# A change to a kernel

A Trainium2 kernel in raw Bass for eight cores. Each change is traced through the code before it is run; then its result is given, and at the end why.

## The inputs

From the reference program:

~~~python
D_MODEL = 1024
BATCH = 1
SEQ = 1024
DEPTH = 2
CHUNK = 64
N_A_LAYERS = DEPTH // 2
N_B_LAYERS = DEPTH - N_A_LAYERS
POOL_WINDOWS = (2, 4, 8, 16)
N_POOL_GROUPS = len(POOL_WINDOWS)
POOL_GROUP_DIM = D_MODEL // N_POOL_GROUPS
HEAD_DIM = 64
N_HEADS = D_MODEL // HEAD_DIM
N_KV_HEADS = 4
GROUP = N_HEADS // N_KV_HEADS
WINDOW = 128
WINDOW_CHUNKS = WINDOW // CHUNK
BAND = WINDOW_CHUNKS * CHUNK
N_BUCKETS = 32
MAX_DISTANCE = 128
D_FF = 4 * D_MODEL
EPS = 1e-6
NEG_INF = -1e30
kernel_name = "yoco_pool_swa_sink_hybrid"
_drawn_inputs = setup_inputs
def setup_inputs(seed: int = 0) -> dict:
    key = jax.random.key(seed)
    ks = jax.random.split(key, 17)
    f32 = jnp.float32
    nrm = lambda k, shp, sc: jax.random.normal(k, shp, f32) * sc
    qd = N_HEADS * HEAD_DIM
    kvd = 2 * N_KV_HEADS * HEAD_DIM
    return {
        "x": nrm(ks[0], (BATCH, SEQ, D_MODEL), 1.0),
        "norm_mix_g": 1.0 + nrm(ks[1], (DEPTH, D_MODEL), 0.02),
        "norm_mlp_g": 1.0 + nrm(ks[2], (DEPTH, D_MODEL), 0.02),
        "pool_w": nrm(ks[3], (N_A_LAYERS, N_POOL_GROUPS, POOL_GROUP_DIM, POOL_GROUP_DIM), POOL_GROUP_DIM ** -0.5),
        "pool_scale": 1.0 + nrm(ks[4], (N_A_LAYERS, D_MODEL), 0.02),
        "norm_kv_g": 1.0 + nrm(ks[5], (D_MODEL,), 0.02),
        "w_kv": nrm(ks[6], (D_MODEL, kvd), D_MODEL ** -0.5),
        "b_kv": nrm(ks[7], (kvd,), 0.02),
        "w_q": nrm(ks[8], (N_B_LAYERS, D_MODEL, qd), D_MODEL ** -0.5),
        "b_q": nrm(ks[9], (N_B_LAYERS, qd), 0.02),
        "sinks": nrm(ks[10], (N_B_LAYERS, N_HEADS), 1.0),
        "rel_bias": nrm(ks[11], (N_BUCKETS, N_HEADS), 0.5),
        "w_o": nrm(ks[12], (N_B_LAYERS, qd, D_MODEL), qd ** -0.5),
        "b_o": nrm(ks[13], (N_B_LAYERS, D_MODEL), 0.02),
        "w_up": nrm(ks[14], (DEPTH, D_MODEL, D_FF), D_MODEL ** -0.5),
        "w_down": nrm(ks[15], (DEPTH, D_FF, D_MODEL), D_FF ** -0.5),
        "norm_f_g": 1.0 + nrm(ks[16], (D_MODEL,), 0.02),
    }
def setup_inputs(seed=0):
    import zlib
    import numpy as np
    out = dict(_drawn_inputs(seed))
    spreads = {}
    factors = {'norm_mix_g': 3.763,
     'pool_scale': 3.856,
     'norm_kv_g': 26.237,
     'b_kv': 116.383,
     'b_q': 8.0,
     'sinks': 64.0,
     'b_o': 112.192,
     'norm_f_g': 23.167,
     'norm_mlp_g': 5.879,
     'rel_bias': 3.649}
    for name, (base, spread) in spreads.items():
        noise = np.random.default_rng([zlib.crc32(name.encode()), seed]).standard_normal(out[name].shape)
        drawn = base * np.exp(spread * noise) if base else spread * noise
        out[name] = __import__('jax').numpy.asarray(drawn.astype(out[name].dtype))
    for name, factor in factors.items():
        out[name] = (out[name] * factor).astype(out[name].dtype)
    return out
~~~

## The kernel

This version passes the check below. Parts that the changes do not touch are left out, as marked.

~~~python
from contextlib import ExitStack
import concourse.bass as bass
import numpy as np
from concourse import mybir
F32 = mybir.dt.float32
F32R = mybir.dt.float32r
ALU = mybir.AluOpType
ACT = mybir.ActivationFunctionType
AX = mybir.AxisListType
P = 128
CORES = 8
SEQ, D, D_FF = 1024, 1024, 4096
DC = D // P
FC = D_FF // P
CHUNK, HEAD_DIM, N_HEADS, N_KV, GROUP = 64, 64, 16, 4, 4
BAND = 2 * CHUNK
KV_D = N_KV * HEAD_DIM
WINDOWS = (2, 4, 8, 16)
GROUP_DIM = D // len(WINDOWS)
N_BUCKETS, MAX_DISTANCE = 32, 128
N_DIAG = 192
EPS = 1e-6
NEG_INF = -1e30
TOK = SEQ // CORES
HALO = CHUNK
L0 = HALO + TOK
LOOK = max(WINDOWS)
OUT_T = L0 // 2
IN_T = OUT_T + LOOK
HB = 512
PIECE = 1024
RAW = 10
SPLIT = 9
UP0 = 0
DOWN0 = UP0 + FC
K0 = DOWN0 + FC
Q0 = K0 + 1
K1 = Q0 + DC // 2
Q1 = K1 + 1
V = Q1 + DC // 2
O = V + 2
UP1 = O + DC
DOWN1 = UP1 + FC
PIECES = DOWN1 + FC
LAST = (slice(0, HB), slice(HB, HB + HB // 2), slice(HB + HB // 2, D))
FINAL = (slice(0, 640), slice(640, D))
WARM_UP, WARM_N = 2, 384
G_MIX0, G_MLP0, G_KV, G_MIX1, G_MLP1, POOL_SCALE = (DC * i for i in range(6))
SINK = 6 * DC
B_K = SINK + N_HEADS // 2
B_Q = B_K + 2
B_O = B_Q + DC
MASK = B_O + DC
N_COLS = MASK + 1
def split_behind(pair):
    def first(i):
        return UP0 + 2 * i + min(SPLIT, SPLIT - 4 + i // 3)
    return range(first(pair), first(pair + 1))
def t5_diagonals():
    n = 127 - np.arange(N_DIAG - 1)
    half = N_BUCKETS // 2
    ret = (n < 0).astype(np.int32) * half
    n = np.abs(n)
    max_exact = half // 2
    large = max_exact + (np.log(np.maximum(n, 1) / max_exact)
                         / np.log(MAX_DISTANCE / max_exact) * (half - max_exact)).astype(np.int32)
    ret = ret + np.where(n < max_exact, n, np.minimum(large, half - 1))
    one_hot = np.zeros((N_BUCKETS, N_DIAG), np.float32)
    one_hot[ret, np.arange(N_DIAG - 1)] = 1.0
    return one_hot
def pool_bands(core):
    bands = np.zeros((IN_T, 2, len(WINDOWS), OUT_T), np.float32)
    i, o = np.arange(IN_T)[:, None], np.arange(OUT_T)[None, :]
    lag = o + LOOK - i
    for tile in range(2):
        pos = TOK * core - HALO + OUT_T * tile + o
        for g, w in enumerate(WINDOWS):
            count = np.where(pos >= 0, np.minimum(pos + 1, w), w).astype(np.float32)
            bands[:, tile, g] = ((lag >= 0) & (lag < w)) / count - (lag == 0)
    return bands
def trunk(nc, x_tok, bands_in_ap, cols_in, pool_w_in, weights, b_v, norm_f_g, rel_bias,
          one_hot_in, ident_in, out):
    ctx = ExitStack()
    with ctx:
        def sb(name, shape, dt=F32):
            return ctx.enter_context(nc.sbuf_tensor(name, shape, dt))
        def sem(name):
            return ctx.enter_context(nc.semaphore(name))
        raw = sb("raw", [P, RAW, PIECE])
        split = sb("split", [P, SPLIT, 2, PIECE], F32R)
        hT = sb("hT", [P, DC, L0])
        h = sb("h", [P, D])
        acts = sb("acts", [P, DC, 2 * L0], F32R)
        q_acts = sb("q_acts", [P, DC, 2 * TOK], F32R)
        tmp_a, tmp_s = sb("tmp_a", [P, 2, HB]), sb("tmp_s", [P, 2, HB])
        squares = sb("squares", [P, 2, L0])
        square_sum = sb("square_sum", [P, L0])
        inv_var0 = sb("inv_var0", [P, L0])
        var1, rstd1 = sb("var1", [P, 2]), sb("rstd1", [P, 2])
        neg_half = sb("neg_half", [P, 2])
        bias = sb("bias", [P, N_HEADS // 2, BAND])
        cols = sb("cols", [P, N_COLS])
        zeros = acts[:, :, :].rearrange("p c n -> p (c n)")[:, 0:WARM_N].bitcast(F32)
        ident, mean_ones = sb("ident", [P, P]), sb("mean_ones", [P, P])
        x_sumsq, x_var, x_rstd = sb("x_sumsq", [P, 2]), sb("x_var", [P, 2]), sb("x_rstd", [P, 2])
        mean3, inv_var3 = sb("mean3", [P, 2]), sb("inv_var3", [P, 2])
        mean4, var4, rstd4 = sb("mean4", [P, 3]), sb("var4", [P, 1]), sb("rstd4", [P, 1])
        neg_max, denom, inv_denom = (sb(n, [P, 4, 4]) for n in ("neg_max", "denom", "inv_denom"))
        with ExitStack() as pooling:
            def sb_pool(name, shape, dt=F32):
                return pooling.enter_context(nc.sbuf_tensor(name, shape, dt))
            sb_pool("behind", [P, FC // 3, 2 * L0])
            x = sb_pool("x", [IN_T, 2, D])
            pool_w = sb_pool("pool_w", [P, 2 * len(WINDOWS), GROUP_DIM])
            bands = sb_pool("bands", [IN_T, 2, len(WINDOWS) * OUT_T])
            bands_r = sb_pool("bands_r", [IN_T, 2, len(WINDOWS) * OUT_T])
            diff = sb_pool("diff", [P, DC, L0])
            one_hot = sb_pool("one_hot", [N_BUCKETS, N_DIAG])
            rel = sb_pool("rel", [N_BUCKETS, N_HEADS])
            diag = sb_pool("diag", [N_HEADS, N_DIAG])
        with ExitStack() as attention:
            def sb_attn(name, shape, dt=F32):
                return attention.enter_context(nc.sbuf_tensor(name, shape, dt))
            kT = sb_attn("kT", [P, 2, L0])
            v = sb_attn("v", [P, 2, KV_D])
# ... lines 126 to 128 left out
            probsT = sb_attn("probsT", [P, 2, 4 * P])
            o_acts = sb_attn("o_acts", [P, DC, 2 * TOK], F32R)
        with ExitStack() as layer1:
            def sb_layer1(name, shape, dt=F32):
                return layer1.enter_context(nc.sbuf_tensor(name, shape, dt))
            sq1 = sb_layer1("sq1", [P, FC, 2 * TOK], F32R)
            gf_row, bv_row = sb_layer1("gf_row", [P, D]), sb_layer1("bv_row", [P, KV_D])
            bias_first = sb_layer1("bias_first", [P, N_HEADS // 2, CHUNK])
        sq0 = sb("sq0", [P, FC, 2 * L0], F32R)
        acts1 = acts[:, :, :].rearrange("p c n -> p (c n)")[:, 0:DC * 2 * TOK].rearrange(
            "p (c n) -> p c n", n=2 * TOK)
        gained = tmp_s[:, :, :].rearrange("p a b -> p (a b)")
        x_squares = tmp_s[:, :, :].rearrange("p a b -> p (a b)")
        h3_squares = bias[:, :, :].rearrange("p (a h) b -> p a (h b)", a=2)
        banks = ctx.enter_context(nc.psum_tensor("banks", [P, 8, HB], F32))
        bank = [banks[:, i, :] for i in range(8)]
        DIAG = bank[1]
        X_T = 4
        DIFF = 0
        MEAN0, MEAN1, RSTD1 = bank[0], bank[0], bank[0]
        KEYS = 4
        Q_OUT = (bank[6], bank[7])
        H_T, VALUES = 0, 2
        Q_T = (bank[1], bank[6])
        PROBS_T = bank[6]
        PV = (bank[7], bank[3], bank[4], bank[5])
        O_OUT = 2
        H3_T = 4
        DOWN_OUT = (banks[:, 2, :], banks[:, 3, 0:HB // 2], banks[:, 7, 0:HB // 2])
        def pool_bank(c):
            return (4 + c) % 8
        def up0_banks(pair):
            return (4, 6, 2)[pair % 3]
        def down0_bank(d):
            return d % 4
        def score_banks(a):
            return (4, 0)[a % 2]
        def up1_bank(b):
            return 4 + (b - 1) % 3 if b else 0
        def sqT_bank(b):
            return 1 - b % 2
        diag_dram = nc.dram_tensor("diag_dram", [N_HEADS, CHUNK, N_DIAG], F32, kind="Internal").ap()
        x_in = [sem(f"x_in{t}") for t in range(2)]
        bands_in = [sem(f"bands_in{t}") for t in range(2)]
        cols_in_sem, pool_w_in_sem, xT_full, xT_copied = (
            sem(n) for n in ("cols_in", "pool_w_in", "xT_full", "xT_copied"))
        rel_in, ident_in_sem, bv_in, gf_in = (sem(n) for n in ("rel_in", "ident_in", "bv_in", "gf_in"))
        raw_in = [sem(f"raw_in{i}") for i in range(RAW // 2)]
        w_hi, w_lo = sem("w_hi"), sem("w_lo")
        multiplied = sem("multiplied")
        zeros_set, consts_set, x_squared, x_var_done, x_rstd_done = (
            sem(n) for n in ("zeros_set", "consts_set", "x_squared", "x_var_done", "x_rstd_done"))
        bands_scaled, diff_full, diff_act, diff_dve = (
            sem(n) for n in ("bands_scaled", "diff_full", "diff_act", "diff_dve"))
        pool_full, h1_done, a_hi, a_lo = (sem(n) for n in ("pool_full", "h1_done", "a_hi", "a_lo"))
        h1_squared, h1_summed, mean0_full, var0_done = (
            sem(n) for n in ("h1_squared", "h1_summed", "mean0_full", "var0_done"))
        diag_full, diag_copied, diag_out, bias_in = (
            sem(n) for n in ("diag_full", "diag_copied", "diag_out", "bias_in"))
        up_copied, up_summed, up_squared, up_hi, up_lo = (
            sem(n) for n in ("up_copied", "up_summed", "up_squared", "up_hi", "up_lo"))
        down_copied, down_summed, h2_done, kvq_hi, kvq_lo = (
            sem(n) for n in ("down_copied", "down_summed", "h2_done", "kvq_hi", "kvq_lo"))
        h2_squared, h2_summed, h2_biased, mean1_full, var1_done, rstd1_done, rstd1_full = (
            sem(n) for n in ("h2_squared", "h2_summed", "h2_biased", "mean1_full", "var1_done", "rstd1_done",
                             "rstd1_full"))
        k_copied, k_summed, k_scaled, k_out, v_full, v_out = (
            sem(n) for n in ("k_copied", "k_summed", "k_scaled", "k_out", "v_full", "v_out"))
        q_out = [sem(f"q_out{half}") for half in range(2)]
        hT_full, h2_out, qT_full, qT_out = (sem(n) for n in ("hT_full", "h2_out", "qT_full", "qT_out"))
        sinks_set, scores_full, logits_done, exp_done, probs_done = (
            sem(n) for n in ("sinks_set", "scores_full", "logits_done", "exp_done", "probs_done"))
        pT_full, pT_copied, pv_full, o_hi, o_lo = (
            sem(n) for n in ("pT_full", "pT_copied", "pv_full", "o_hi", "o_lo"))
        o_full, h3_done, h3_squared, h3T_full, h3_hi, h3_lo = (
            sem(n) for n in ("o_full", "h3_done", "h3_squared", "h3T_full", "h3_hi", "h3_lo"))
        relu_done, sq_done, sqT_full, sq_hi, sq_lo = (
            sem(n) for n in ("relu_done", "sq_done", "sqT_full", "sq_hi", "sq_lo"))
        down_full, h4_done, h4_squared, h4_gained, mean4_summed, var4_done, rstd4_done = (
            sem(n) for n in ("down_full", "h4_done", "h4_squared", "h4_gained", "mean4_summed", "var4_done",
                             "rstd4_done"))
        final_done = [sem(f"final_done{e}") for e in range(len(FINAL))]
        out_done = sem("out_done")
        dve_step = sem("dve_step")
        block = ctx.enter_context(nc.Block())
        @block.sync
        def _(sp):
            sp.dma_start(x[:, 0, :], x_tok[0]).then_inc(x_in[0], 16)
            sp.dma_start(ident[:, :], ident_in).then_inc(ident_in_sem, 16)
            sp.dma_start(x[:, 1, :], x_tok[1]).then_inc(x_in[1], 16)
            for t in range(2):
                sp.dma_start(bands[:, t, :], bands_in_ap[t]).then_inc(bands_in[t], 16)
            sp.dma_start(cols[:, :], cols_in).then_inc(cols_in_sem, 16)
            sp.dma_start(pool_w[:, :, :], pool_w_in).then_inc(pool_w_in_sem, 16)
            for j in range(PIECES // 2):
                slot = j % (RAW // 2)
                if 2 * j >= RAW:
                    sp.wait_ge(w_lo, 2 * j + 2 - RAW)
                sp.dma_start(raw[:, 2 * slot:2 * slot + 2, :], weights[j].rearrange(
                    "p (e n) -> p e n", e=2)).then_inc(raw_in[slot], 16)
            for e in (1, 0):
                sp.wait_ge(final_done[e], 1)
                sp.dma_start(out[:, FINAL[e]], h[:, FINAL[e]]).then_inc(out_done, 16)
            sp.wait_ge(out_done, len(FINAL) * 16)
        @block.gpsimd
        def _(pool):
            pool.dma_start(rel[:, :], rel_bias).then_inc(rel_in, 16)
            pool.dma_start(one_hot[:, :], one_hot_in).then_inc(rel_in, 16)
            pool.memset(neg_half[:, :], -0.5)
            pool.memset(mean_ones[:, :], 1.0 / D).then_inc(consts_set, 1)
            pool.wait_ge(consts_set, 1)
            for t in range(2):
                pool.wait_ge(x_squared, t + 1)
                pool.tensor_scalar(x_var[0:IN_T, t:t + 1], x_sumsq[0:IN_T, t:t + 1], 1.0 / D, EPS, ALU.mult,
                                   ALU.add).then_inc(x_var_done, 1)
                pool.wait_ge(x_var_done, t + 1)
                pool.tensor_tensor(x_rstd[0:IN_T, t:t + 1], x_var[0:IN_T, t:t + 1], neg_half[0:IN_T, 0:1],
                                   ALU.pow).then_inc(x_rstd_done, 1)
            pool.wait_ge(diag_copied, 1)
            pool.dma_start(diag_dram, diag[:, :].rearrange("h (a n) -> h a n", a=1).to_broadcast(
                [N_HEADS, CHUNK, N_DIAG])).then_inc(diag_out, 16)
            pool.wait_ge(diag_out, 16)
            for r in range(2):
                skewed = bass.AP(diag_dram.tensor, r * CHUNK * N_DIAG + CHUNK - 1,
                                 [[N_DIAG - 1, CHUNK], [2 * CHUNK * N_DIAG, N_HEADS // 2], [1, BAND]])
                pool.dma_start(bias[CHUNK * r:CHUNK * r + CHUNK, :, :], skewed).then_inc(bias_in, 16)
            pool.wait_ge(multiplied, K0)
            for a in range(4):
                pairs = 4 * (a // 2)
                pool.tensor_copy(probs[:, a, :, BAND], cols[:, SINK + pairs:SINK + pairs + 4]).then_inc(
                    sinks_set, 1)
            pool.dma_start(bv_row[:, :], b_v.partition_broadcast(P)).then_inc(bv_in, 16)
            pool.dma_start(gf_row[:, :], norm_f_g.partition_broadcast(P)).then_inc(gf_in, 16)
            pool.wait_ge(var1_done, 1)
            pool.tensor_tensor(rstd1[:, :], var1[:, :], neg_half[:, :], ALU.pow).then_inc(rstd1_done, 1)
            pool.wait_ge(var4_done, 1)
            pool.tensor_tensor(rstd4[:, :], var4[:, :], neg_half[:, 0:1], ALU.pow).then_inc(rstd4_done, 1)
        @block.scalar
        def _(act):
            def gain(first, c):
                return cols[:, first + c:first + c + 1]
            def split_hi(p):
                if p >= PIECES:
                    return
                if p >= SPLIT:
                    act.wait_ge(multiplied, p - SPLIT + 1)
                j = p // 2
                act.wait_ge(raw_in[j % (RAW // 2)], 16 * (j // (RAW // 2) + 1))
                act.activation(split[:, p % SPLIT, 0, :], raw[:, p % RAW, :], ACT.Copy).then_inc(w_hi, 1)
            for t in range(2):
                act.wait_ge(x_in[t], 16)
                if t:
                    act.wait_ge(x_squared, t)
                act.activation(x_squares[0:IN_T, :], x[:, t, :], ACT.Square,
                               accum_out=x_sumsq[0:IN_T, t:t + 1]).then_inc(x_squared, 1)
            for i in range(4):
                t, k = i // 2, i % 2
                act.wait_ge(xT_full, i + 1)
                x_half = bank[X_T + i][:, 0:4 * IN_T].rearrange("p (c n) -> p c n", n=IN_T)
                act.activation(hT[:, 4 * k:4 * k + 4, t * OUT_T:(t + 1) * OUT_T], x_half[:, :, LOOK:IN_T],
                               ACT.Copy).then_inc(xT_copied, 1)
            act.wait_ge(cols_in_sem, 16)
            for c in (0, 1, 4, 5):
                act.wait_ge(diff_full, 2 * (c // 2) + 2)
                act.activation(diff[:, c, :], banks[:, DIFF + c // 2, (c % 2) * L0:(c % 2 + 1) * L0], ACT.Copy,
                               scale=gain(G_MIX0, c)).then_inc(diff_act, 1)
# ... lines 295 to 301 left out
            def square_h1(c):
                if c >= 2:
                    act.wait_ge(h1_summed, c - 1)
                act.activation(squares[:, c % 2, :], hT[:, c, :], ACT.Square).then_inc(h1_squared, 1)
            for pair in range(FC // 2):
                f = 2 * pair
                b = up0_banks(pair)
                act.wait_ge(multiplied, UP0 + f + 2)
                if pair >= 2:
                    act.wait_ge(up_squared, pair - 1)
                act.activation(tmp_a[:, pair % 2, 0:2 * L0].rearrange("p (a n) -> p a n", a=2),
                               banks[:, b:b + 2, L0:2 * L0], ACT.Copy).then_inc(up_copied, 1)
                early, *late = split_behind(pair)
# ... lines 315 to 327 left out
            def copy_down0(d):
                act.wait_ge(multiplied, DOWN0 + 4 * d + 4)
                if d == 0:
                    act.wait_ge(up_lo, FC // 2)
                if d >= 2:
                    act.wait_ge(h2_done, d - 1)
                act.activation(tmp_a[:, d % 2, 0:L0], bank[down0_bank(d)][:, L0:2 * L0],
                               ACT.Copy).then_inc(down_copied, 1)
            def kvq_high(d):
                act.wait_ge(h2_done, d + 1)
                act.activation(acts[:, d, 0:L0], hT[:, d, :], ACT.Copy, scale=gain(G_KV, d))
                act.activation(q_acts[:, d, 0:TOK], hT[:, d, HALO:L0], ACT.Copy,
                               scale=gain(G_MIX1, d)).then_inc(kvq_hi, 1)
                if d >= 2:
                    act.wait_ge(h2_summed, d - 1)
                act.activation(squares[:, d % 2, :], hT[:, d, :], ACT.Square).then_inc(h2_squared, 1)
            def add_output_bias(d):
                act.wait_ge(kvq_lo, d + 1)
                act.wait_ge(h2_squared, d + 1)
                act.activation(hT[:, d, HALO:L0], hT[:, d, HALO:L0], ACT.Identity,
                               bias=gain(B_O, d)).then_inc(h2_biased, 1)
# ... lines 349 to 369 left out
            for i in range(2):
                act.activation(kT[:, i, :], tmp_s[:, 0, i * L0:(i + 1) * L0], ACT.Identity,
                               bias=cols[:, B_K + i:B_K + i + 1]).then_inc(k_out, 1)
            def copy_qT(i):
                act.wait_ge(qT_full, i + 1)
                for g in range(GROUP):
                    tile = GROUP * i + g
                    last = act.activation(qT[:, i, :, g, :], Q_T[i][:, g * P:(g + 1) * P].rearrange(
                        "p (n t) -> p n t", n=2), ACT.Identity, bias=cols[:, B_Q + tile:B_Q + tile + 1])
                last.then_inc(qT_out, 1)
            def exponentials(a):
                act.wait_ge(logits_done, a + 1)
                for s in range(4):
                    row = probs[:, a, s, 0:BAND + 1]
                    last = act.activation(row, row, ACT.Exp, bias=neg_max[:, a, s:s + 1],
                                          accum_out=denom[:, a, s:s + 1])
                last.then_inc(exp_done, 1)
            def copy_probsT(a):
                act.wait_ge(pT_full, a + 1)
                if a >= 2:
                    act.wait_ge(pv_full, a - 1)
                act.activation(probsT[:, a % 2, :], PROBS_T, ACT.Copy).then_inc(pT_copied, 1)
            def copy_stream(e):
                act.wait_ge(hT_full, e + 1)
                act.activation(h[:, e * HB:(e + 1) * HB], bank[H_T + e], ACT.Copy).then_inc(h2_out, 1)
            def output_high(a):
                i, n = a // 2, a % 2
                act.wait_ge(pv_full, a + 1)
                act.activation(o_acts[:, 4 * i:4 * i + 4, n * CHUNK:(n + 1) * CHUNK],
                               PV[a][:, 0:256].rearrange("p (g t) -> p g t", t=CHUNK),
                               ACT.Copy).then_inc(o_hi, 1)
# ... lines 401 to 427 left out
            def h3_high(c):
                act.wait_ge(h3T_full, c // 2 + 1)
                act.activation(acts1[:, c, 0:TOK], bank[H3_T + c // 2][:, (c % 2) * P:(c % 2 + 1) * P],
                               ACT.Copy, scale=gain(G_MLP1, c)).then_inc(h3_hi, 1)
            def square_h3(half):
                act.activation(h3_squares[:, half, :], h[:, half * HB:(half + 1) * HB], ACT.Square, scale=D ** -0.5,
                               accum_out=mean3[:, half:half + 1]).then_inc(h3_squared, 1)
            for c in range(DC):
                h3_high(c)
            def relu_squared(b):
                act.wait_ge(multiplied, UP1 + 4 * b + 4)
                if b >= 2:
                    act.wait_ge(sqT_full, b - 1)
                act.activation(tmp_a[:, b % 2, :], bank[up1_bank(b)], ACT.Relu).then_inc(relu_done, 1)
                act.wait_ge(relu_done, b + 1)
                act.activation(tmp_s[:, b % 2, :], tmp_a[:, b % 2, :], ACT.Square).then_inc(sq_done, 1)
            def squares_high(b):
                act.wait_ge(sqT_full, b + 1)
                act.activation(sq1[:, 4 * b:4 * b + 4, 0:TOK], bank[sqT_bank(b)].rearrange(
                    "p (a n) -> p a n", a=4), ACT.Copy).then_inc(sq_hi, 1)
# ... lines 448 to 461 left out
            for e, part in enumerate(LAST):
                act.wait_ge(h4_done, e + 1)
                if e:
                    act.wait_ge(h4_squared, e)
                act.activation(tmp_a[:, 0, 0:part.stop - part.start], h[:, part], ACT.Square, scale=D ** -0.5,
                               accum_out=mean4[:, e:e + 1]).then_inc(h4_squared, 1)
            act.wait_ge(rstd4_done, 1)
            act.wait_ge(h4_gained, len(LAST))
            act.activation(h[:, FINAL[1]], gained[:, FINAL[1]], ACT.Copy, scale=rstd4[:, :]).then_inc(
                final_done[1], 1)
        @block.tensor
        def _(pe):
            def part(p, q_, n):
                return split[:, p % SPLIT, q_, :].rearrange("p (c n) -> p c n", n=n)
            pe.wait_ge(zeros_set, 1)
            for _ in range(WARM_UP):
                pe.matmul(bank[0][:, 0:WARM_N], zeros[:, 0:P], zeros[:, :], start=True, stop=True)
            pe.wait_ge(ident_in_sem, 16)
            for t in range(2):
                pe.wait_ge(x_in[t], 16)
                for c in range(DC):
                    mm = pe.transpose(bank[X_T + 2 * t + c // 4][:, (c % 4) * IN_T:(c % 4 + 1) * IN_T],
                                      x[:, t, c * P:(c + 1) * P], ident[0:IN_T, 0:IN_T])
                    if c % 4 == 3:
                        mm.then_inc(xT_full, 1)
            for t in range(2):
                pe.wait_ge(x_in[t], 16)
                pe.wait_ge(bands_scaled, t + 1)
                for c in range(DC):
                    g = c // 2
                    mm = pe.matmul(banks[:, DIFF + g, (c % 2) * L0 + t * OUT_T:(c % 2) * L0 + (t + 1) * OUT_T],
                                   x[:, t, c * P:(c + 1) * P], bands_r[:, t, g * OUT_T:(g + 1) * OUT_T],
                                   start=True, stop=True)
                    if t:
                        mm.then_inc(diff_full, 1)
            pe.wait_ge(pool_w_in_sem, 16)
            for c in range(DC):
                g, m = c // 2, c % 2
                pe.wait_ge((diff_act, diff_dve)[g % 2], 2 * (g // 2) + 2)
# ... lines 501 to 505 left out
                mm.then_inc(pool_full, 1)
            def high_weights(p, dst, moving, chunks=range(8), first=True):
                hi = part(p, 0, P)
                pe.wait_ge(w_hi, p + 1)
                for c in chunks:
                    pe.matmul(dst[:, 0:2 * L0], hi[:, c, :], moving[:, c, :], start=first and c == 0, stop=False)
            def low_weights(p, dst, moving, last=True):
                lo = part(p, 1, P)
                pe.wait_ge(w_lo, p + 1)
                for c in range(8):
                    mm = pe.matmul(dst[:, 0:L0], lo[:, c, :], moving[:, c, 0:L0], start=False,
                                   stop=last and c == 7)
                return mm
# ... lines 519 to 528 left out
            for f in range(4, FC):
                pair = f // 2
                dst = bank[up0_banks(pair) + f % 2]
                if f == 4:
                    pe.wait_ge(h1_done, DC)
                elif f % 2 == 0 and pair >= 3:
                    pe.wait_ge(up_summed, pair - 2)
                high_weights(UP0 + f, dst, acts)
                low_weights(UP0 + f, dst, acts).then_inc(multiplied, 1)
                if f == 7:
                    pe.wait_ge(rel_in, 2 * 16)
                    pe.matmul(DIAG[0:N_HEADS, 0:N_DIAG], rel[:, :], one_hot[:, :], start=True,
                              stop=True).then_inc(diag_full, 1)
                if f == 19:
                    pe.wait_ge(consts_set, 1)
                    pe.wait_ge(h1_summed, DC)
                    pe.matmul(MEAN0[:, 0:L0], mean_ones[:, :], square_sum[:, :], start=True,
                              stop=True).then_inc(mean0_full, 1)
            for d in range(DC):
                for j in range(4):
                    if d == 0:
                        pe.wait_ge(up_lo, 4 * j + 4)
                    if d == 0 and j == 0:
                        pe.wait_ge(var0_done, 1)
                    if j == 0 and d >= 4:
                        pe.wait_ge(down_summed, d - 3)
                    p, squares8 = DOWN0 + 4 * d + j, sq0[:, 8 * j:8 * j + 8, :]
                    high_weights(p, bank[down0_bank(d)], squares8, first=j == 0)
                    low_weights(p, bank[down0_bank(d)], squares8, last=j == 3).then_inc(multiplied, 1)
            def key_chunk(c):
                p = K0 if c < 4 else K1
                hi, lo = part(p, 0, KV_D), part(p, 1, KV_D)
                pe.wait_ge(kvq_lo, c + 1)
                pe.wait_ge(w_lo, p + 1)
                for i in range(2):
                    dst, k_cols = bank[KEYS + i], slice(i * P, (i + 1) * P)
                    pe.matmul(dst[:, 0:2 * L0], hi[:, c % 4, k_cols], acts[:, c, :], start=c == 0, stop=False)
                    mm = pe.matmul(dst[:, 0:L0], lo[:, c % 4, k_cols], acts[:, c, 0:L0], start=False,
                                   stop=c == DC - 1)
                return mm
            def three_passes(dst, x_hi, x_lo, p, w, start, stop):
                pe.wait_ge(w_lo, p + 1)
                pe.matmul(dst, x_hi, split[:, p % SPLIT, 0, w], start=start, stop=False)
                pe.matmul(dst, x_lo, split[:, p % SPLIT, 0, w], start=False, stop=False)
                return pe.matmul(dst, x_hi, split[:, p % SPLIT, 1, w], start=False, stop=stop)
            def query_chunk(half, c):
                pe.wait_ge(kvq_lo, c + 1)
                return three_passes(Q_OUT[half], q_acts[:, c, 0:TOK], q_acts[:, c, TOK:2 * TOK],
                                    (Q0, Q1)[half] + c // 2, slice(c % 2 * HB, (c % 2 + 1) * HB), c == 0,
                                    c == DC - 1)
            def value_chunk(n, c):
                return three_passes(bank[VALUES + n][:, 0:KV_D], acts[:, c, CHUNK * n:CHUNK * n + P],
                                    acts[:, c, L0 + CHUNK * n:L0 + CHUNK * n + P], V + c // 4,
                                    slice(c % 4 * KV_D, (c % 4 + 1) * KV_D), c == 0, c == DC - 1)
# ... lines 583 to 601 left out
            def transpose_queries(half):
                pe.wait_ge(q_out[half], 1)
                for g in range(GROUP):
                    tile = GROUP * half + g
                    mm = pe.transpose(Q_T[half][:, g * P:(g + 1) * P], q[:, tile * P:(tile + 1) * P], ident[:, :])
                mm.then_inc(qT_full, 1)
# ... lines 608 to 624 left out
            def transpose_probs(a):
                pe.wait_ge(probs_done, a + 1)
                if a == 0:
                    pe.wait_ge(qT_out, 2)
                else:
                    pe.wait_ge(pT_copied, a)
                for s in range(4):
                    mm = pe.transpose(PROBS_T[:, s * P:(s + 1) * P], probs[:, a, s, 0:BAND], ident[:, :])
                mm.then_inc(pT_full, 1)
            def weighted_values(a):
# ... lines 635 to 642 left out
                for s in range(2):
                    k = 2 * i + s
                    mm = pe.matmul(PV[a][HEAD_DIM * s:HEAD_DIM * (s + 1), 0:256],
                                   v[:, n, k * HEAD_DIM:(k + 1) * HEAD_DIM],
                                   probsT[:, a % 2, s * 256:(s + 1) * 256], start=True, stop=True)
                mm.then_inc(pv_full, 1)
            def transpose_stream(e):
                pe.wait_ge(h2_biased, DC)
                pe.wait_ge(logits_done, 4)
                for d in range(4 * e, 4 * e + 4):
                    mm = pe.transpose(bank[H_T + e][:, (d % 4) * P:(d % 4 + 1) * P], hT[:, d, HALO:L0],
                                      ident[:, :])
                mm.then_inc(hT_full, 1)
            def output_chunk(c, halves=(0, 1)):
                for e in halves:
                    mm = three_passes(bank[O_OUT + e], o_acts[:, c, 0:TOK], o_acts[:, c, TOK:2 * TOK], O + c,
                                      slice(e * HB, (e + 1) * HB), c == 0, c == DC - 1)
                return mm
            query_chunk(1, 0)
            query_chunk(1, 1).then_inc(multiplied, 1)
            query_chunk(1, 2)
            pe.wait_ge(ident_in_sem, 16)
            pe.wait_ge(rstd1_done, 1)
            pe.matmul(RSTD1[:, 0:P], rstd1[:, 0:1].to_broadcast([P, P]), ident[:, :], start=True, stop=True)
            pe.matmul(RSTD1[:, P:L0], rstd1[:, 1:2].to_broadcast([P, P]), ident[:, P - HALO:P], start=True,
                      stop=True).then_inc(rstd1_full, 1)
            query_chunk(1, 3).then_inc(multiplied, 1)
            query_chunk(1, 4)
            query_chunk(1, 5).then_inc(multiplied, 1)
            transpose_queries(0)
            query_chunk(1, 6)
            query_chunk(1, 7).then_inc(multiplied, 1)
            scores(0)
            transpose_queries(1)
# ... lines 677 to 708 left out
            def transpose_h3(b):
                pe.wait_ge(h3_done, b // 2 + 1)
                for k in range(2):
                    c = 2 * b + k
                    mm = pe.transpose(bank[H3_T + b][:, k * P:(k + 1) * P], h[:, c * P:(c + 1) * P], ident[:, :])
                mm.then_inc(h3T_full, 1)
# ... lines 715 to 725 left out
            def transpose_squares(b):
                pe.wait_ge(sq_done, b + 1)
                if b >= 2:
                    pe.wait_ge(sq_lo, b - 1)
                for k in range(4):
                    mm = pe.transpose(bank[sqT_bank(b)][:, k * P:(k + 1) * P], tmp_s[:, b % 2, k * P:(k + 1) * P],
                                      ident[:, :])
                mm.then_inc(sqT_full, 1)
# ... lines 734 to 757 left out
            def down_chunk(k, e):
                return three_passes(DOWN_OUT[e], sq1[:, k, 0:TOK], sq1[:, k, TOK:2 * TOK], DOWN1 + k, LAST[e],
                                    k == 0, k == FC - 1)
# ... lines 761 to 778 left out
        def _(dve):
            steps = [0]
            def then_next(ins):
                steps[0] += 1
                ins.then_inc(dve_step, 1)
                dve.wait_ge(dve_step, steps[0])
            def gain(first, c):
                return cols[:, first + c:first + c + 1]
            def split_lo(p):
                if p >= PIECES:
                    return
                dve.wait_ge(w_hi, p + 1)
                dve.tensor_tensor(split[:, p % SPLIT, 1, :], raw[:, p % RAW, :],
                                  split[:, p % SPLIT, 0, :].bitcast(F32), ALU.subtract).then_inc(w_lo, 1)
            dve.memset(zeros, 0.0).then_inc(zeros_set, 1)
            for t in range(2):
                dve.wait_ge(bands_in[t], 16)
                dve.wait_ge(x_rstd_done, t + 1)
                dve.tensor_scalar(bands_r[:, t, :], bands[:, t, :], x_rstd[0:IN_T, t:t + 1], None,
                                  ALU.mult).then_inc(bands_scaled, 1)
            dve.wait_ge(cols_in_sem, 16)
            for c in (2, 3, 6, 7):
                dve.wait_ge(diff_full, 2 * (c // 2) + 2)
                dve.tensor_scalar(diff[:, c, :], banks[:, DIFF + c // 2, (c % 2) * L0:(c % 2 + 1) * L0],
                                  gain(G_MIX0, c), None, ALU.mult).then_inc(diff_dve, 1)
            def a_low(c):
                dve.wait_ge(h1_done, c + 1)
                dve.wait_ge(a_hi, c + 1)
                dve.scalar_tensor_tensor(acts[:, c, L0:2 * L0], hT[:, c, :], gain(G_MLP0, c),
                                         acts[:, c, 0:L0].bitcast(F32), ALU.mult, ALU.subtract).then_inc(a_lo, 1)
            dve.wait_ge(xT_copied, 4)
            for c in range(DC):
                dve.wait_ge(pool_full, c + 1)
                dve.scalar_tensor_tensor(hT[:, c, :], bank[pool_bank(c)][:, 0:L0],
                                         gain(POOL_SCALE, c), hT[:, c, :], ALU.mult, ALU.add).then_inc(h1_done, 1)
                if c >= 2:
                    a_low(c - 2)
# ... lines 816 to 819 left out
            def sum_squares(squared, summed, c):
                dve.wait_ge(squared, c + 1)
                if c == 0:
                    dve.tensor_copy(square_sum[:, :], squares[:, 0, :]).then_inc(summed, 1)
                else:
                    dve.wait_ge(summed, c)
                    dve.tensor_tensor(square_sum[:, :], square_sum[:, :], squares[:, c % 2, :],
                                      ALU.add).then_inc(summed, 1)
            for pair in range(FC // 2):
                f = 2 * pair
                b = up0_banks(pair)
                t = tmp_a[:, pair % 2, 0:2 * L0].rearrange("p (a n) -> p a n", a=2)
                s = tmp_s[:, pair % 2, 0:2 * L0].rearrange("p (a n) -> p a n", a=2)
                dve.wait_ge(up_copied, pair + 1)
                dve.tensor_tensor(t, banks[:, b:b + 2, 0:L0], t, ALU.add).then_inc(up_summed, 1)
                dve.wait_ge(up_summed, pair + 1)
                if pair >= 2:
                    dve.wait_ge(up_hi, pair - 1)
                dve.scalar_tensor_tensor(s, t, 0.0, t, ALU.max, ALU.mult).then_inc(up_squared, 1)
                early, *late = split_behind(pair)
                split_lo(early)
# ... lines 841 to 848 left out
                if pair == 10:
                    dve.wait_ge(mean0_full, 1)
                    dve.tensor_scalar(inv_var0[:, :], MEAN0[:, 0:L0], EPS, None, ALU.add).then_inc(var0_done, 1)
                    dve.wait_ge(var0_done, 1)
                    then_next(dve.reciprocal(inv_var0[:, :], inv_var0[:, :]))
            def add_down0(d):
                t = tmp_a[:, d % 2, 0:L0]
                dve.wait_ge(down_copied, d + 1)
                dve.tensor_tensor(t, bank[down0_bank(d)][:, 0:L0], t, ALU.add).then_inc(down_summed, 1)
                dve.wait_ge(down_summed, d + 1)
                then_next(dve.tensor_tensor(t, t, inv_var0[:, :], ALU.mult))
                dve.tensor_tensor(hT[:, d, :], hT[:, d, :], t, ALU.add).then_inc(h2_done, 1)
            def kvq_low(d):
                dve.wait_ge(h2_done, d + 1)
# ... lines 863 to 888 left out
            keys = tmp_s[:, 0, 0:2 * L0].rearrange("p (a n) -> p a n", a=2)
            dve.tensor_tensor(keys, banks[:, KEYS:KEYS + 2, 0:L0], keys, ALU.add).then_inc(k_summed, 1)
            dve.wait_ge(mean1_full, 1)
            dve.tensor_scalar(var1[:, :], MEAN1[:, 0:2], EPS, None, ALU.add).then_inc(var1_done, 1)
            split_lo(O)
            dve.wait_ge(rstd1_full, 1)
            dve.wait_ge(k_summed, 1)
            dve.tensor_tensor(keys, keys, RSTD1[:, 0:L0].rearrange("p (a n) -> p a n", a=1).to_broadcast(
                [P, 2, L0]), ALU.mult).then_inc(k_scaled, 1)
            def values_out(n):
                if n == 0:
                    dve.wait_ge(v_full, 1)
                else:
                    dve.wait_ge(multiplied, O)
                dve.wait_ge(bv_in, 16)
                dve.scalar_tensor_tensor(v[:, n, :], bank[VALUES + n][:, 0:KV_D], rstd1[:, n:n + 1],
                                         bv_row[:, :], ALU.mult, ALU.add).then_inc(v_out, 1)
            dve.wait_ge(multiplied, K1)
            dve.tensor_scalar(q[:, 0:HB], Q_OUT[0], rstd1[:, 1:2], None, ALU.mult).then_inc(q_out[0], 1)
            for p in range(O + 1, O + 4):
                split_lo(p)
            def logits(a):
# ... lines 911 to 923 left out
                dve.tensor_reduce(neg_max[:, a, :], probs[:, a, :, 0:BAND + 1], AX.X, ALU.max,
                                  negate=True).then_inc(logits_done, 1)
            def softmax(a):
                dve.wait_ge(exp_done, a + 1)
                then_next(dve.reciprocal(inv_denom[:, a, :], denom[:, a, :]))
                w = probs[:, a, :, 0:BAND]
                dve.tensor_tensor(w, w, inv_denom[:, a, :].rearrange("p (a b) -> p a b", b=1).to_broadcast(
                    [P, 4, BAND]), ALU.mult).then_inc(probs_done, 1)
            def output_low(a):
                i, n = a // 2, a % 2
                dve.wait_ge(o_hi, a + 1)
                dve.tensor_tensor(o_acts[:, 4 * i:4 * i + 4, TOK + n * CHUNK:TOK + (n + 1) * CHUNK],
                                  PV[a][:, 0:256].rearrange("p (g t) -> p g t", t=CHUNK),
                                  o_acts[:, 4 * i:4 * i + 4, n * CHUNK:(n + 1) * CHUNK].bitcast(F32),
                                  ALU.subtract).then_inc(o_lo, 1)
# ... lines 939 to 958 left out
            def h3_low(c):
                dve.wait_ge(h3_hi, 2 * (c // 2) + 2)
                dve.scalar_tensor_tensor(acts1[:, c, TOK:2 * TOK],
                                         bank[H3_T + c // 2][:, (c % 2) * P:(c % 2 + 1) * P], gain(G_MLP1, c),
                                         acts1[:, c, 0:TOK].bitcast(F32), ALU.mult,
                                         ALU.subtract).then_inc(h3_lo, 1)
            def add_output(e):
                hs = h[:, e * HB:(e + 1) * HB]
                dve.wait_ge(h2_out, e + 1)
                dve.tensor_tensor(hs, bank[O_OUT + e], hs, ALU.add).then_inc(h3_done, 1)
            dve.wait_ge(o_full, 1)
            add_output(0)
# ... lines 971 to 981 left out
            def squares_low(b):
                dve.wait_ge(sq_hi, b + 1)
                dve.tensor_tensor(sq1[:, 4 * b:4 * b + 4, TOK:2 * TOK], bank[sqT_bank(b)].rearrange(
                    "p (a n) -> p a n", a=4), sq1[:, 4 * b:4 * b + 4, 0:TOK].bitcast(F32),
                    ALU.subtract).then_inc(sq_lo, 1)
# ... lines 987 to 997 left out
            for p in range(DOWN1 + 10, PIECES):
                split_lo(p)
            dve.wait_ge(gf_in, 16)
            for e, part in enumerate(LAST):
                if e < len(LAST) - 1:
# ... lines 1003 to 1005 left out
                dve.scalar_tensor_tensor(h[:, part], DOWN_OUT[e], inv_var3[:, 1:2], h[:, part], ALU.mult,
                                         ALU.add).then_inc(h4_done, 1)
                dve.wait_ge(h4_done, e + 1)
                dve.tensor_tensor(gained[:, part], h[:, part], gf_row[:, part], ALU.mult).then_inc(h4_gained, 1)
            dve.wait_ge(h4_squared, 2)
            dve.tensor_tensor(mean4[:, 0:1], mean4[:, 0:1], mean4[:, 1:2], ALU.add).then_inc(mean4_summed, 1)
            dve.wait_ge(h4_squared, 3)
            dve.wait_ge(mean4_summed, 1)
            dve.tensor_scalar(var4[:, :], mean4[:, 0:1], mean4[:, 2:3], EPS, ALU.add,
                              ALU.add).then_inc(var4_done, 1)
            dve.wait_ge(rstd4_done, 1)
            dve.wait_ge(h4_gained, 3)
            dve.tensor_scalar(h[:, FINAL[0]], gained[:, FINAL[0]], rstd4[:, :], None,
                              ALU.mult).then_inc(final_done[0], 1)
def kernel(**inputs):
    import numpy as _np
# ... lines 1022 to 1025 left out
    def columns(g):
        return g.reshape(DC, P).T
    def pair_heads(w, axis):
        w = _np.moveaxis(w, axis, 0)
        w = w.reshape(2, 2, GROUP, HEAD_DIM, *w.shape[1:]).swapaxes(1, 2).reshape(w.shape)
        return _np.moveaxis(w, 0, axis)
    def pieces(w, rows, width):
        r, c = w.shape
        w = w.reshape(r // rows, rows // P, P, c // width, width)
        return w.transpose(3, 0, 2, 1, 4).reshape(-1, P, PIECE)
# ... lines 1036 to 1074 left out
    args = [nc.dram_tensor(f"in_{name}", feeds[0][f"in_{name}"].shape, _mybir.dt.float32,
# ... lines 1076 to 1078 left out
    args.append(nc.dram_tensor("out_y", (TOK, D), _mybir.dt.float32, kind="ExternalOutput").ap())
# ... lines 1080 to 1083 left out
~~~

## The check

Each version is built for the chip and then run in the instruction-level simulator with its race detector on. The run must end, and the outputs must be finite and agree with the reference within bounds. A version can fail by a data race, a semaphore race, a deadlock, NaN or inf, wrong values, a read of memory that it has not written, or a refusal by the build. The simulator fills memory that was never written with NaN and refuses most reads of bytes that still belong to an earlier tile.

## Change 1, to the kernel above

~~~diff
--- before.py
+++ after.py
@@ -1,9 +1,11 @@
 from contextlib import ExitStack
+import math
 import concourse.bass as bass
 import numpy as np
 from concourse import mybir
 F32 = mybir.dt.float32
 F32R = mybir.dt.float32r
+BF16 = mybir.dt.bfloat16
 ALU = mybir.AluOpType
 ACT = mybir.ActivationFunctionType
 AX = mybir.AxisListType
@@ -44,7 +46,7 @@
 PIECES = DOWN1 + FC
 LAST = (slice(0, HB), slice(HB, HB + HB // 2), slice(HB + HB // 2, D))
 FINAL = (slice(0, 640), slice(640, D))
-WARM_UP, WARM_N = 2, 384
+WARM_UP, FILL, WARM_N = 4, 1, 384
 G_MIX0, G_MLP0, G_KV, G_MIX1, G_MLP1, POOL_SCALE = (DC * i for i in range(6))
 SINK = 6 * DC
 B_K = SINK + N_HEADS // 2
@@ -102,7 +104,7 @@
         cols = sb("cols", [P, N_COLS])
         zeros = acts[:, :, :].rearrange("p c n -> p (c n)")[:, 0:WARM_N].bitcast(F32)
         ident, mean_ones = sb("ident", [P, P]), sb("mean_ones", [P, P])
-        x_sumsq, x_var, x_rstd = sb("x_sumsq", [P, 2]), sb("x_var", [P, 2]), sb("x_rstd", [P, 2])
+        x_sumsq, x_rstd = sb("x_sumsq", [P, 2]), sb("x_rstd", [P, 2])
         mean3, inv_var3 = sb("mean3", [P, 2]), sb("inv_var3", [P, 2])
         mean4, var4, rstd4 = sb("mean4", [P, 3]), sb("var4", [P, 1]), sb("rstd4", [P, 1])
         neg_max, denom, inv_denom = (sb(n, [P, 4, 4]) for n in ("neg_max", "denom", "inv_denom"))
@@ -110,7 +112,7 @@
             def sb_pool(name, shape, dt=F32):
                 return pooling.enter_context(nc.sbuf_tensor(name, shape, dt))
             sb_pool("behind", [P, FC // 3, 2 * L0])
-            x = sb_pool("x", [IN_T, 2, D])
+            x = sb_pool("x", [IN_T, 2, D + 16])
             pool_w = sb_pool("pool_w", [P, 2 * len(WINDOWS), GROUP_DIM])
             bands = sb_pool("bands", [IN_T, 2, len(WINDOWS) * OUT_T])
             bands_r = sb_pool("bands_r", [IN_T, 2, len(WINDOWS) * OUT_T])
@@ -138,7 +140,7 @@
         acts1 = acts[:, :, :].rearrange("p c n -> p (c n)")[:, 0:DC * 2 * TOK].rearrange(
             "p (c n) -> p c n", n=2 * TOK)
         gained = tmp_s[:, :, :].rearrange("p a b -> p (a b)")
-        x_squares = tmp_s[:, :, :].rearrange("p a b -> p (a b)")
+        x_squares = [tile[0:IN_T, :, :].rearrange("p a b -> p (a b)").bitcast(BF16) for tile in (tmp_s, tmp_a)]
         h3_squares = bias[:, :, :].rearrange("p (a h) b -> p a (h b)", a=2)
         banks = ctx.enter_context(nc.psum_tensor("banks", [P, 8, HB], F32))
         bank = [banks[:, i, :] for i in range(8)]
@@ -172,12 +174,12 @@
         bands_in = [sem(f"bands_in{t}") for t in range(2)]
         cols_in_sem, pool_w_in_sem, xT_full, xT_copied = (
             sem(n) for n in ("cols_in", "pool_w_in", "xT_full", "xT_copied"))
-        rel_in, ident_in_sem, bv_in, gf_in = (sem(n) for n in ("rel_in", "ident_in", "bv_in", "gf_in"))
+        rel_in, ident_set, bv_in, gf_in = (sem(n) for n in ("rel_in", "ident_set", "bv_in", "gf_in"))
         raw_in = [sem(f"raw_in{i}") for i in range(RAW // 2)]
         w_hi, w_lo = sem("w_hi"), sem("w_lo")
         multiplied = sem("multiplied")
-        zeros_set, consts_set, x_squared, x_var_done, x_rstd_done = (
-            sem(n) for n in ("zeros_set", "consts_set", "x_squared", "x_var_done", "x_rstd_done"))
+        zeros_set, consts_set, x_padded, x_squared, x_rstd_done = (
+            sem(n) for n in ("zeros_set", "consts_set", "x_padded", "x_squared", "x_rstd_done"))
         bands_scaled, diff_full, diff_act, diff_dve = (
             sem(n) for n in ("bands_scaled", "diff_full", "diff_act", "diff_dve"))
         pool_full, h1_done, a_hi, a_lo = (sem(n) for n in ("pool_full", "h1_done", "a_hi", "a_lo"))
@@ -213,12 +215,8 @@
         block = ctx.enter_context(nc.Block())
         @block.sync
         def _(sp):
-            sp.dma_start(x[:, 0, :], x_tok[0]).then_inc(x_in[0], 16)
-            sp.dma_start(ident[:, :], ident_in).then_inc(ident_in_sem, 16)
-            sp.dma_start(x[:, 1, :], x_tok[1]).then_inc(x_in[1], 16)
             for t in range(2):
-                sp.dma_start(bands[:, t, :], bands_in_ap[t]).then_inc(bands_in[t], 16)
-            sp.dma_start(cols[:, :], cols_in).then_inc(cols_in_sem, 16)
+                sp.dma_start(x[:, t, 0:D], x_tok[t]).then_inc(x_in[t], 16)
             sp.dma_start(pool_w[:, :, :], pool_w_in).then_inc(pool_w_in_sem, 16)
             for j in range(PIECES // 2):
                 slot = j % (RAW // 2)
@@ -232,18 +230,18 @@
             sp.wait_ge(out_done, len(FINAL) * 16)
         @block.gpsimd
         def _(pool):
+            pool.memset(ident[:, :], 1.0).then_inc(consts_set, 1)
+            pool.memset(neg_half[:, :], -0.5).then_inc(consts_set, 1)
+            pool.wait_ge(consts_set, 2)
+            pool.affine_select(ident[:, :], ident[:, :], [[-1, P]], ALU.is_equal, 0.0, base=0,
+                               channel_multiplier=1).then_inc(ident_set, 1)
+            pool.memset(mean_ones[:, :], 1.0 / D).then_inc(consts_set, 1)
+            for t in range(2):
+                pool.wait_ge(x_squared, t + 1)
+                pool.tensor_tensor(x_rstd[0:IN_T, t:t + 1], x_sumsq[0:IN_T, t:t + 1], neg_half[0:IN_T, 0:1],
+                                   ALU.pow).then_inc(x_rstd_done, 1)
             pool.dma_start(rel[:, :], rel_bias).then_inc(rel_in, 16)
             pool.dma_start(one_hot[:, :], one_hot_in).then_inc(rel_in, 16)
-            pool.memset(neg_half[:, :], -0.5)
-            pool.memset(mean_ones[:, :], 1.0 / D).then_inc(consts_set, 1)
-            pool.wait_ge(consts_set, 1)
-            for t in range(2):
-                pool.wait_ge(x_squared, t + 1)
-                pool.tensor_scalar(x_var[0:IN_T, t:t + 1], x_sumsq[0:IN_T, t:t + 1], 1.0 / D, EPS, ALU.mult,
-                                   ALU.add).then_inc(x_var_done, 1)
-                pool.wait_ge(x_var_done, t + 1)
-                pool.tensor_tensor(x_rstd[0:IN_T, t:t + 1], x_var[0:IN_T, t:t + 1], neg_half[0:IN_T, 0:1],
-                                   ALU.pow).then_inc(x_rstd_done, 1)
             pool.wait_ge(diag_copied, 1)
             pool.dma_start(diag_dram, diag[:, :].rearrange("h (a n) -> h a n", a=1).to_broadcast(
                 [N_HEADS, CHUNK, N_DIAG])).then_inc(diag_out, 16)
@@ -276,10 +274,12 @@
                 act.wait_ge(raw_in[j % (RAW // 2)], 16 * (j // (RAW // 2) + 1))
                 act.activation(split[:, p % SPLIT, 0, :], raw[:, p % RAW, :], ACT.Copy).then_inc(w_hi, 1)
             for t in range(2):
+                act.dma_start(bands[:, t, :], bands_in_ap[t]).then_inc(bands_in[t], 16)
+            act.dma_start(cols[:, :], cols_in).then_inc(cols_in_sem, 16)
+            act.wait_ge(x_padded, 1)
+            for t in range(2):
                 act.wait_ge(x_in[t], 16)
-                if t:
-                    act.wait_ge(x_squared, t)
-                act.activation(x_squares[0:IN_T, :], x[:, t, :], ACT.Square,
+                act.activation(x_squares[t][:, 0:D + 1], x[:, t, 0:D + 1], ACT.Square,
                                accum_out=x_sumsq[0:IN_T, t:t + 1]).then_inc(x_squared, 1)
             for i in range(4):
                 t, k = i // 2, i % 2
@@ -476,7 +476,7 @@
             pe.wait_ge(zeros_set, 1)
             for _ in range(WARM_UP):
                 pe.matmul(bank[0][:, 0:WARM_N], zeros[:, 0:P], zeros[:, :], start=True, stop=True)
-            pe.wait_ge(ident_in_sem, 16)
+            pe.wait_ge(ident_set, 1)
             for t in range(2):
                 pe.wait_ge(x_in[t], 16)
                 for c in range(DC):
@@ -484,8 +484,9 @@
                                       x[:, t, c * P:(c + 1) * P], ident[0:IN_T, 0:IN_T])
                     if c % 4 == 3:
                         mm.then_inc(xT_full, 1)
-            for t in range(2):
-                pe.wait_ge(x_in[t], 16)
+                if t == 0:
+                    for _ in range(FILL):
+                        pe.matmul(bank[0][:, 0:WARM_N], zeros[:, 0:P], zeros[:, :], start=True, stop=True)
                 pe.wait_ge(bands_scaled, t + 1)
                 for c in range(DC):
                     g = c // 2
@@ -540,7 +541,7 @@
                     pe.matmul(DIAG[0:N_HEADS, 0:N_DIAG], rel[:, :], one_hot[:, :], start=True,
                               stop=True).then_inc(diag_full, 1)
                 if f == 19:
-                    pe.wait_ge(consts_set, 1)
+                    pe.wait_ge(consts_set, 3)
                     pe.wait_ge(h1_summed, DC)
                     pe.matmul(MEAN0[:, 0:L0], mean_ones[:, :], square_sum[:, :], start=True,
                               stop=True).then_inc(mean0_full, 1)
@@ -661,7 +662,7 @@
             query_chunk(1, 0)
             query_chunk(1, 1).then_inc(multiplied, 1)
             query_chunk(1, 2)
-            pe.wait_ge(ident_in_sem, 16)
+            pe.wait_ge(ident_set, 16)
             pe.wait_ge(rstd1_done, 1)
             pe.matmul(RSTD1[:, 0:P], rstd1[:, 0:1].to_broadcast([P, P]), ident[:, :], start=True, stop=True)
             pe.matmul(RSTD1[:, P:L0], rstd1[:, 1:2].to_broadcast([P, P]), ident[:, P - HALO:P], start=True,
@@ -791,11 +792,12 @@
                 dve.tensor_tensor(split[:, p % SPLIT, 1, :], raw[:, p % RAW, :],
                                   split[:, p % SPLIT, 0, :].bitcast(F32), ALU.subtract).then_inc(w_lo, 1)
             dve.memset(zeros, 0.0).then_inc(zeros_set, 1)
+            dve.memset(x[:, :, D:D + 1], math.sqrt(D * EPS)).then_inc(x_padded, 1)
             for t in range(2):
                 dve.wait_ge(bands_in[t], 16)
                 dve.wait_ge(x_rstd_done, t + 1)
-                dve.tensor_scalar(bands_r[:, t, :], bands[:, t, :], x_rstd[0:IN_T, t:t + 1], None,
-                                  ALU.mult).then_inc(bands_scaled, 1)
+                dve.tensor_scalar(bands_r[:, t, :], bands[:, t, :], x_rstd[0:IN_T, t:t + 1], math.sqrt(D),
+                                  ALU.mult, ALU.mult).then_inc(bands_scaled, 1)
             dve.wait_ge(cols_in_sem, 16)
             for c in (2, 3, 6, 7):
                 dve.wait_ge(diff_full, 2 * (c // 2) + 2)
~~~

### Trace

1. The diff, hunk by hunk:
 - Imports: `math` and `BF16` are added.
 - `WARM_UP` goes from 2 to 4; `FILL` = 1 is new.
 - `x_var` is dropped (8 bytes); `x` becomes `[IN_T, 2, D + 16]`, with IN_T = 112.
 - `x_squares` becomes two bf16 views, over `tmp_s` and `tmp_a`.
 - Semaphores: `ident_in_sem` becomes `ident_set`, `x_var_done` goes, `x_padded` is new.
 - SP loses the ident, bands and cols loads; x lands in `0:D`.
 - Pool builds `ident` by memset and `affine_select`, takes one pow per tile, and loads rel and one_hot later.
 - ACT issues bands and cols, waits for `x_padded`, and squares `0:D + 1`.
 - PE waits `ident_set` at 1, merges its two t loops with a fill matmul, waits `consts_set` at 3 at f == 19, and waits `ident_set` at 16 in the query section.
 - DVE pads x and multiplies the bands by sqrt(D).

2. Space and aliasing. The growth is 2*16*4 = 128 bytes in the pooling stack. Its total is 15360 (behind) + 8320 (x) + 8192 + 3072 + 3072 + 6144 + 768 + 64 + 768 = 45760 bytes, under the 49152 of `sq0`, if `sq0` overlays it. Could the shift put a pooling tensor under another `sq0` chunk of 1536 bytes? x ended at 23552 and now ends at 23680, both in chunk 15. pool_w ends at 31872 instead of 31744, both in chunk 20. one_hot starts at 44160 instead of 44032, both in chunk 28. diag covers 44992 to 45760, in chunk 29 as before. For these tensors the chunk indices are unchanged, so the shift adds no overlap there.

3. Who writes each byte of x? The DMAs write `x[:, t, 0:D]`; `dve.memset(x[:, :, D:D + 1], math.sqrt(D * EPS)).then_inc(x_padded, 1)` writes column 1024 for both tiles. ACT reads `0:D + 1` behind `act.wait_ge(x_padded, 1)` and `act.wait_ge(x_in[t], 16)`. Columns 1025 to 1039 are read by no printed line. The writes are disjoint and both are waited on.

4. Arithmetic. The accumulator holds sum(x^2) + D*EPS. Pow -0.5, then times sqrt(D), gives (sum/D + EPS)^-0.5, the old value. The bf16 output is only scratch. The ScalarE tables page says the accumulator adds the fp32 results, and `x_sumsq` is F32. Each view has 2048 bf16 elements against 1025 used, on 112 partitions. The two tiles use different scratch, so dropping the wait between them leaves no overlapping write. `tmp_a` is next written by `up_copied` activations behind `multiplied`, which follows the whole chain from `x_squared` through bands_scaled. The DVE instruction carries one fp32 pointer scalar and one immediate, with SBUF operands.

5. Pool's order. The memsets of `ident` and `neg_half` each increment `consts_set`; `pool.wait_ge(consts_set, 2)` needs both. `affine_select` then keeps 1.0 where partition minus column is 0, which is the identity. The mean_ones memset brings the count to 3, and it comes after the wait for 2 on the same queue, so a count of 2 has one meaning. PE's f == 19 wait for 3 covers mean_ones. `neg_half` is covered for the pow. Pow reads `x_sumsq` behind `x_squared` t + 1.

6. Does the new start order form a cycle? ACT issues three DMAs, waits for DVE's pad, and squares tiles 0 and 1 with no PE dependence. Pool emits `x_rstd_done` 1 and 2. DVE waits for `bands_in[t]`, issued by ACT before its first wait, then scales. PE does tile 0's transposes, one fill, waits `bands_scaled` 1, eight diff matmuls, tile 1's transposes, waits `bands_scaled` 2, eight more. ACT's `xT_full` waits for 3 and 4 come after both squares, so nothing loops. rel and one_hot now load after the pows, and PE's `rel_in` wait for 32 at f == 7 is met by Pool without PE's later work.

7. PSUM in the merged loop. The fill writes `bank[0]` columns 0:384 before any diff matmul. Tile 0 goes to columns 0:96 and 192:288 of banks 0 to 3, tile 1 to 96:192 and 288:384, each a single start matmul. The TensorE page says matmuls complete in program order, so the fill cannot overwrite diff data. Meanwhile ACT reads banks 4 and 5 and PE transposes into 6 and 7, so no bank meets two engines. `zeros` aliases `acts`; the first write of `acts` is after h1, which depends on the diff matmuls that follow the fill on PE.

8. The `ident_set` counts. The increments of that name are `channel_multiplier=1).then_inc(ident_set, 1)`, executed once outside any loop. The old semaphore received 16 from a DMA; that DMA is removed. First wait: `pe.wait_ge(ident_set, 1)`, met. Second wait, after `query_chunk(1, 2)`: `pe.wait_ge(ident_set, 16)`. Could another line raise it to 16? The name is created by this diff, and left-out lines are untouched by it, so none can hold an increment. The value stays 1, and 16 is never reached.

9. Following that wait. PE stops before the RSTD1 matmuls, so `rstd1_full` never rises. DVE waits in `dve.wait_ge(rstd1_full, 1)`, and `k_scaled` never comes. ACT and SP starve later: `multiplied` stops, raw pieces stop cycling, and `final_done` is never incremented. This is certain on every schedule and independent of data.

10. Remaining places. `kernel`, `kvq_low`, `logits`, `scores` and `weighted_values` are partly left out and are not guessed at. Moving bands and cols to the ACT queue keeps them as plain loads on an HWDGE engine, with their own semaphores waited at 16.

11. Weighing. Steps 2 to 7 found no race or bad read before the query section. The stale constant 16 against a semaphore that tops out at 1 is the only fault found, and it blocks the tensor queue for good. The forecast is a hang at `pe.wait_ge(ident_set, 16)`.

Verdict before the run: it deadlocks (chance of passing: 2 in 100).

### Result

The version deadlocked.

~~~text
DeadlockException: Deadlock detected!
simulate(): machine quiescent with 8 timeline(s) still parked — deadlock:
  Core 0: PE is stuck at I-2406 (EventSemaphore, just before kernel.py:667): ident_set (Sem109) is 1 and must be >= 16. Everything found on this core that adds to it has run; PL I-208 (TensorScalarAffineSelect, kernel.py:236) is the last in program order.
  Core 0: PL is stuck at I-231 (TensorTensor, kernel.py:263): var4_done (Sem196) is 0 and must be >= 1. DVE I-4117 (TensorScalarPtr, kernel.py:1016) would add 1, but comes 142 instructions after I-3853, where DVE is stuck.
  Core 0: SP is stuck at I-137 (DMACopy, kernel.py:225): w_lo (Sem118) is 77 and must be >= 78. DVE I-3858 (TensorTensor, kernel.py:792) would add 1, but comes 3 instructions after I-3853, where DVE is stuck; 70 more instructions would add to it.
  Core 0: ACT is stuck at I-686 (Activation, kernel.py:371): k_scaled (Sem160) is 0 and must be >= 1. DVE I-3854 (TensorTensor, kernel.py:898) would add 1, but comes 1 instruction after I-3853, where DVE is stuck.
  Core 0: DVE is stuck at I-3853 (EventSemaphore, just before kernel.py:898): rstd1_full (Sem157) is 0 and must be >= 1. PE I-2408 (Matmult, kernel.py:668) would add 1, but comes 2 instructions after I-2406, where PE is stuck.
~~~

## Trying a fix

Step 8 of the trace found this fault. The message shows it: PE is stuck at I-2406 before kernel.py:667, where `ident_set` (Sem109) is 1 and must be >= 16, and Pool's I-208 was the last to add. The repair must make this wait ask for the 1 that `affine_select` gives; the other printed wait already does.

~~~diff
--- before.py
+++ after.py
@@ -663,5 +663,5 @@
             query_chunk(1, 1).then_inc(multiplied, 1)
             query_chunk(1, 2)
-            pe.wait_ge(ident_set, 16)
+            pe.wait_ge(ident_set, 1)
             pe.wait_ge(rstd1_done, 1)
             pe.matmul(RSTD1[:, 0:P], rstd1[:, 0:1].to_broadcast([P, P]), ident[:, :], start=True, stop=True)
~~~

`ident_set` reaches 1 once and never changes, so the wait passes and still orders PE's read of `ident` after Pool's `affine_select`. PE then issues the RSTD1 matmuls, which release DVE, ACT, SP and Pool in turn. No space or semaphore count changes. The remaining risk is a fault after the query section, or wrong values from the new x scaling, that the deadlock hid; the change touches nothing later, so this is small. Chance of passing: 94 in 100.

The patched version passed the check.

The pass confirms that the wait for 16 was the fault and that the version then ends with correct outputs; it was not run on a chip. The patch cures the fault: PE still waits for the `affine_select` that completes `ident`, and no order is added. It gives up no overlap and no part of the change, and the printed lines show no other wait on `ident_set` to mend.

## Why change 1 failed

A wait may ask for no more than the increments can supply; this follows from the code and the message. Before the change the `ident` load supplied the 16 that the later PE wait still asks for. A chip would hang too (not run): the debugging-hangs page of the Trainium skill lists an unsatisfiable set of semaphore waits as a cause.

The trace in hindsight. The forecast was right. Step 8 decided it, and step 9's chain through `rstd1_full`, `k_scaled` and the starved SP matches the message. The recounted sums hold: 45760 bytes in the pooling stack, `x_padded` and `consts_set` at 1 and 3, and the fill's columns 0:384. Step 2 left open, with "if", whether `sq0` overlays the pooling tensors; this did not bear on the verdict. The patched version keeps the merged loop, the padding and the bf16 scratch, so the doubts closed in steps 3 to 7 did not fail the simulator's check; for the chip that settles nothing.

To carry over. When a DMA that adds 16 is replaced by a compute instruction that adds 1, list every wait on that semaphore across all engines and compare each threshold with the new total, including waits far from the edited section.
